# A change to a kernel

A Trainium2 kernel in raw Bass. Each change is traced through the code before it is run; then its result is given, and at the end why.

## The inputs

From the reference program:

~~~python
D_MODEL = 1024
BATCH = 1
SEQ = 512
DEPTH = 1
DEC_BATCH = 1
DEC_SEQ = 64
PAST_LEN = 512
CHUNK = 64
N_META = 16
EPS = 1e-6
ATT_HEADS = 8
ATT_KV_HEADS = 4
ATT_HEAD_DIM = 64
ATT_GROUP = ATT_HEADS // ATT_KV_HEADS
ATT_WIDTH = ATT_HEADS * ATT_HEAD_DIM
ATT_KV_WIDTH = ATT_KV_HEADS * ATT_HEAD_DIM
Q_BLOCK = 128
FORGET_BIAS_INIT = 3.0
HG_HEADS = 4
HG_KEY_DIM = 128
HG_VAL_DIM = 128
HG_KEY_WIDTH = HG_HEADS * HG_KEY_DIM
HG_VAL_WIDTH = HG_HEADS * HG_VAL_DIM
MIX_WIDTH = ATT_WIDTH + HG_VAL_WIDTH
IN_SPLITS = (ATT_WIDTH, ATT_KV_WIDTH, ATT_KV_WIDTH, ATT_HEADS,
             HG_KEY_WIDTH, HG_KEY_WIDTH, HG_VAL_WIDTH, HG_VAL_WIDTH)
IN_OFFSETS = tuple(int(o) for o in np.cumsum((0,) + IN_SPLITS))
IN_WIDTH = IN_OFFSETS[-1]
PEER_HEADS = 8
PEER_N_KEYS = 128
PEER_N_EXPERTS = PEER_N_KEYS * PEER_N_KEYS
PEER_TOPK = 16
PEER_HALF = 128
PEER_QUERY_DIM = 2 * PEER_HALF
PEER_TOKEN_BLOCK = 256
kernel_name = "fox_hgrn2_peer_streaming_step"
def setup_inputs(seed: int = 0) -> dict:
    key = jax.random.key(seed)
    ks = jax.random.split(key, 19)
    f32 = jnp.float32
    def nrm(k, shape, scale):
        return jax.random.normal(k, shape, f32) * scale
    return {
        "x_prompt": nrm(ks[0], (BATCH, SEQ, D_MODEL), 1.0),
        "x_sample": nrm(ks[1], (DEC_BATCH, DEC_SEQ, D_MODEL), 1.0),
        "cache_k": nrm(ks[2], (DEPTH, DEC_BATCH, PAST_LEN, ATT_KV_HEADS, ATT_HEAD_DIM), 1.0),
        "cache_v": nrm(ks[3], (DEPTH, DEC_BATCH, PAST_LEN, ATT_KV_HEADS, ATT_HEAD_DIM), 1.0),
        "cache_logf": jax.nn.log_sigmoid(FORGET_BIAS_INIT + nrm(ks[4], (DEPTH, DEC_BATCH, PAST_LEN, ATT_HEADS), 1.0)),
        "state_hgrn": nrm(ks[5], (DEPTH, DEC_BATCH, HG_HEADS, HG_KEY_DIM, HG_VAL_DIM), 0.5),
        "meta_tokens": nrm(ks[6], (N_META, D_MODEL), 1.0),
        "w_in": nrm(ks[7], (DEPTH, D_MODEL, IN_WIDTH), D_MODEL ** -0.5),
        "b_forget": FORGET_BIAS_INIT + nrm(ks[8], (DEPTH, ATT_HEADS), 0.1),
        "hg_lb_logits": nrm(ks[9], (DEPTH + 1, HG_KEY_WIDTH), 0.5),
        "hg_norm_gain": 1.0 + nrm(ks[10], (DEPTH, HG_VAL_WIDTH), 0.02),
        "w_out": nrm(ks[11], (DEPTH, MIX_WIDTH, D_MODEL), MIX_WIDTH ** -0.5),
        "norm1_gain": 1.0 + nrm(ks[12], (DEPTH, D_MODEL), 0.02),
        "norm2_gain": 1.0 + nrm(ks[13], (DEPTH, D_MODEL), 0.02),
        "peer_w_query": nrm(ks[14], (DEPTH, D_MODEL, PEER_HEADS * PEER_QUERY_DIM), D_MODEL ** -0.5),
        "peer_sub_keys": nrm(ks[15], (DEPTH, PEER_HEADS, 2, PEER_N_KEYS, PEER_HALF), PEER_HALF ** -0.5),
        "peer_expert_u": nrm(ks[16], (DEPTH, PEER_N_EXPERTS, D_MODEL), D_MODEL ** -0.5),
        "peer_expert_v": nrm(ks[17], (DEPTH, PEER_N_EXPERTS, D_MODEL), PEER_HEADS ** -0.5),
        "final_norm_gain": 1.0 + nrm(ks[18], (D_MODEL,), 0.02),
    }
def setup_inputs(seed=0):
    import zlib
    import numpy as np
    out = dict(_drawn_inputs(seed))
    spreads = {}
    factors = {'cache_logf': 10.075, 'hg_norm_gain': 3.152, 'final_norm_gain': 8.407, 'norm2_gain': 3.485}
    for name, (base, spread) in spreads.items():
        noise = np.random.default_rng([zlib.crc32(name.encode()), seed]).standard_normal(out[name].shape)
        drawn = base * np.exp(spread * noise) if base else spread * noise
        out[name] = __import__('jax').numpy.asarray(drawn.astype(out[name].dtype))
    for name, factor in factors.items():
        out[name] = (out[name] * factor).astype(out[name].dtype)
    return out
~~~

## The kernel

This version passes the check below. Parts that the changes do not touch are left out, as marked.

~~~python
from contextlib import ExitStack
import concourse.bass as bass
from concourse import mybir
F32 = mybir.dt.float32
I32 = mybir.dt.int32
U32 = mybir.dt.uint32
ALU = mybir.AluOpType
ACT = mybir.ActivationFunctionType
AX_X = mybir.AxisListType.X
P = 128
D = 1024
DC = D // P
EPS = 1e-6
N_META = 16
N_SAMPLE = 64
SEQ = 512
PAST = 512
TILES = 1 + SEQ // P
# ... lines 19 to 21 left out
HD = 64
HG = 4
HK = 128
HW = HG * HK
# ... lines 26 to 31 left out
PH = 8
NKEY = 128
TOPK = 16
SLOTS = PH * TOPK
GROUP = 16
S_GROUPS = SLOTS // 2 // GROUP
# ... lines 38 to 56 stand in the diff
          y_prompt, y_sample, new_k_prompt, new_v_prompt, new_logf_prompt, new_state_prompt,
          new_k_sample, new_v_sample, new_logf_sample, new_state_sample):
    with ExitStack() as ctx:
        def sb(name, shape, dt=F32):
            return ctx.enter_context(nc.sbuf_tensor(name, shape, dt))
        def sem(name):
            return ctx.enter_context(nc.semaphore(name))
        PA, PB, PC, PD = [ctx.enter_context(nc.psum_tensor(n, [P, D], F32)) for n in ("PA", "PB", "PC", "PD")]
        staged = nc.dram_tensor("staged", (TILES, P, ST_W), F32, kind="Internal").ap()
        x1_dram = nc.dram_tensor("x1_dram", (TILES, P, D), F32, kind="Internal").ap()
# ... lines 67 to 103 stand in the diff
        negmax = small[:, 48:56]
        psums = small[:, 56:64]
        carry = small[0:1, 64:72]
# ... lines 107 to 116 stand in the diff
        tk_idxf = lev[:, 2560:2816].rearrange("p (m k) -> p m k", k=TOPK)
        top_val = lev[:, 2816:2944].rearrange("p (h k) -> p h k", k=TOPK)
# ... lines 119 to 124 left out
        const_in, gain_in, final_gain_in, lb_in, hgain_in = (sem(n) for n in (
# ... lines 126 to 132 left out
        cleared, past_in, act_in, wq_in, x2_in, keys_in = (sem(n) for n in (
# ... lines 134 to 136 left out
        sc_done, sc_max, p_done, pt_done, pt_evac, o_done, att_done = (sem(n) for n in (
            "sc_done", "sc_max", "p_done", "pt_done", "pt_evac", "o_done", "att_done"))
        hg_in, hg_in_evac, lev_ready, lev_exp, lev_mul, ke_done, ke_evac = (sem(n) for n in (
            "hg_in", "hg_in_evac", "lev_ready", "lev_exp", "lev_mul", "ke_done", "ke_evac"))
        gram_done, at_ready, ho_done, ho_evac, st_done, st_new, mix_ready = (sem(n) for n in (
            "gram_done", "at_ready", "ho_done", "ho_evac", "st_done", "st_new", "mix_ready"))
        mixt_done, mixt_evac, out_done, x1_ready, h2_ready, x1_saved, h2t_done, h2t_evac = (sem(n) for n in (
# ... lines 144 to 156 stand in the diff
            past = [(P * b, P) for b in range(PAST // P)]
            return [(0, N_SAMPLE, k_sample, SAMPLE_KEYS, past + [(PAST, N_SAMPLE)]),
                    (META0, N_META, k_prompt, N_META, [(0, N_META)])]
        def value_rows(t, q0, block, n, g):
            cols = slice(HD * g, HD * (g + 1))
# ... lines 162 to 181 left out
        def ends(t):
            return [(0, 0, P, PB)] if t else [(1, 0, N_SAMPLE, PB), (0, META0, N_META, PD)]
        def ends_before(t):
# ... lines 185 to 196 stand in the diff
            sp.dma_start(lb[:, HW:2 * HW], hg_lb_logits[1].partition_broadcast(P)).then_inc(lb_in, 16)
            sp.dma_start(hgain[:, :], hg_norm_gain[0].partition_broadcast(P)).then_inc(hgain_in, 16)
            sp.wait_ge(x_clear, 1)
            sp.dma_start(xt[0:N_SAMPLE, :], x_sample[0]).then_inc(x_in, 16)
            sp.dma_start(xt[META0:META1, :], meta_tokens).then_inc(x_in, 16)
            for c in range(DC):
                sp.dma_start(w_in_sb[:, c, :], w_in[0, c * P:(c + 1) * P, :]).then_inc(w_in_in[c], 16)
            for t in range(TILES):
# ... lines 205 to 210 left out
                for of_sample, of_prompt, at, n in ((new_k_sample, new_k_prompt, SK, KV_W),
                                                    (new_v_sample, new_v_prompt, SV, KV_W),
                                                    (new_logf_sample, new_logf_prompt, SLF, HEADS)):
                    if t:
                        first = N_META + (t - 1) * P
                        sp.dma_start(of_prompt[first:first + P], act[:, at:at + n]).then_inc(stored, 16)
                    else:
                        sp.dma_start(of_sample, act[0:N_SAMPLE, at:at + n]).then_inc(stored, 16)
                        sp.dma_start(of_prompt[0:N_META], act[META0:META1, at:at + n]).then_inc(stored, 16)
# ... lines 220 to 227 stand in the diff
            for par in range(2):
# ... lines 229 to 235 left out
            sp.dma_start(v_pr[0:N_META, 0, :], staged[0, META0:META1, SV:SV + KV_W]).then_inc(past_in, 16)
            for t in range(1, TILES):
                sp.dma_start(v_pr[:, t, :], staged[t, :, SV:SV + KV_W]).then_inc(past_in, 16)
# ... lines 239 to 262 stand in the diff
                    for lo in (0, half):
                        sp.dma_start(idx_all[lo:lo + half, 0:half], idx_new[0:half, lo:lo + half]).then_inc(idx_in, 16)
                        sp.dma_start(gate_all[lo:lo + half, 0:half], gate_new[0:half, lo:lo + half]).then_inc(idx_in, 16)
# ... lines 266 to 279 stand in the diff
                sp.wait_ge(y_ready, t + 1)
                if t:
                    sp.dma_start(y_prompt[0, (t - 1) * P:t * P, :], x1_all[:, t * D:(t + 1) * D]).then_inc(y_saved, 16)
                else:
                    sp.dma_start(y_sample[0], x1_all[0:N_SAMPLE, 0:D]).then_inc(y_saved, 16)
            sp.wait_ge(y_saved, 16 * TILES)
# ... lines 286 to 304 stand in the diff
            def link(ins):
                steps[0] += 1
                ins.then_inc(act_step, 1)
                eng.wait_ge(act_step, steps[0])
            roots = [0]
            def inverse_root(n):
                roots[0] += 1
                eng.wait_ge(square_ready, roots[0])
                link(eng.activation(rstd[:, 0:n], ss[:, 0:n], ACT.Ln))
                eng.activation(rstd[:, 0:n], rstd[:, 0:n], ACT.Exp, scale=-0.5).then_inc(root_ready, 1)
# ... lines 315 to 351 left out
            for t in range(TILES):
# ... lines 353 to 405 left out
                eng.activation(rows_t[:, :], PA[:, :], ACT.Copy).then_inc(mixt_evac, 1)
                inverse_root(1)
                eng.wait_ge(h2t_done, t + 1)
                eng.activation(rows_t[:, :], PA[:, :], ACT.Copy).then_inc(h2t_evac, 1)
# ... lines 410 to 431 stand in the diff
            pe.wait_ge(const_in, 16)
# ... lines 433 to 460 left out
            for t in range(TILES):
# ... lines 462 to 502 left out
                def values(a, q, h):
# ... lines 504 to 507 left out
                    for i, (k0, k) in enumerate(blocks):
                        p0 = D * (a % 2) + k0
# ... lines 510 to 512 left out
                    for i, (k0, k) in enumerate(blocks):
                        at = D * (a % 2) + i * P
# ... lines 515 to 530 left out
                for h in range(HG):
                    cols = slice(h * HK, (h + 1) * HK)
# ... lines 533 to 544 left out
                def grams(h):
                    if h >= 2:
                        pe.wait_ge(at_ready, HG * t + h - 1)
                    psum = (PC, PA)[h % 2]
# ... lines 549 to 577 left out
                for c in range(DC):
                    last = pe.transpose(PA[:, c * P:(c + 1) * P], rows[:, c * P:(c + 1) * P], ident)
# ... lines 580 to 597 stand in the diff
                    for m in range(PH):
                        first = (n * PH + m) * P
# ... lines 600 to 602 left out
                    last.then_inc(pq_done, 1)
                pe.wait_ge(keys_in, 16 * (t + 1))
                pe.wait_ge(x1_ready, t + 1)
                for n, psum in enumerate((PA, PB)):
                    pe.wait_ge(pq_evac, 2 * t + n + 1)
                    for m in range(PH):
                        i = n * PH + m
# ... lines 610 to 626 stand in the diff
            def link(ins):
                steps[0] += 1
                ins.then_inc(dve_step, 1)
                eng.wait_ge(dve_step, steps[0])
            roots = [0]
            def inverse_root(n, width):
                roots[0] += 1
                x, y, z = ss[:, 0:n], rstd[:, 0:n], newton[:, 0:n]
                eng.tensor_scalar(x, x, 1.0 / width, EPS, ALU.mult, ALU.add).then_inc(square_ready, 1)
                eng.wait_ge(root_ready, roots[0])
                link(eng.tensor_tensor(z, y, y, ALU.mult))
                link(eng.tensor_tensor(z, z, x, ALU.mult))
                link(eng.tensor_scalar(z, z, -0.5, 1.5, ALU.mult, ALU.add))
                link(eng.tensor_tensor(y, y, z, ALU.mult))
            def mean_square(src, scratch):
# ... lines 642 to 647 stand in the diff
            eng.tensor_tensor(lb[:, HW:2 * HW], lb[:, HW:2 * HW], act[:, 0:HW], ALU.subtract).then_inc(lb_less, 1)
# ... lines 649 to 662 left out
            for t in range(TILES):
# ... lines 664 to 689 left out
                eng.tensor_tensor(act[:, SHG:SHG + 512], PD[:, 512:1024], w2[:, 1024:1536],
                                  ALU.mult).then_inc(staged_dve, 1)
# ... lines 692 to 694 left out
            eng.wait_ge(cleared, 3)
# ... lines 696 to 701 stand in the diff
                eng.wait_ge(cleared, 6)
                for par in range(2):
                    if t:
                        first = N_META + P * (t - 1)
                        eng.tensor_copy(k_prompt[0:HD, par:HEADS:2, first:first + P], turned).then_inc(k_ready, 1)
                    else:
                        link(eng.tensor_copy(k_sample[0:HD, par:HEADS:2, PAST:SAMPLE_KEYS], turned[:, :, 0:N_SAMPLE]))
                        eng.tensor_copy(k_prompt[0:HD, par:HEADS:2, 0:N_META],
                                        turned[:, :, META0:META1]).then_inc(k_ready, 1)
                for b, (_, _, n, keys, first, _, _) in enumerate(f_blocks(t)):
                    eng.wait_ge(f_done, f_before(t) + b + 1)
                    sums = PC[0:1, :].rearrange("p (h q) -> p h q", h=HEADS)
# ... lines 714 to 719 stand in the diff
                        eng.wait_ge(sc_done, a + 1)
                        psum = (PA, PB)[a % 2]
                        for k0 in ([n - m] if n // 512 == (n - m) // 512 or n <= 512 else [n - m, 512]):
                            k1 = 512 if (n > 512 and k0 < 512) else n
                            j = k0 - (n - m)
                            link(eng.tensor_tensor(psum[0:m, k0:k1], psum[0:m, k0:k1],
                                                   consts[0:m, C_MASK + j:C_MASK + j + k1 - k0], ALU.add))
                        link(eng.tensor_reduce(negmax[0:m, h:h + 1], psum[0:m, 0:n], AX_X, ALU.max))
# ... lines 728 to 738 stand in the diff
                                      psums[0:m, :].unsqueeze(2).to_broadcast([m, HEADS, HD]),
                                      ALU.mult).then_inc(att_done, 1)
                eng.wait_ge(hg_in_evac, 2 * (t + 1))
                sums = w1[:, 0:HW]
# ... lines 743 to 748 stand in the diff
# ... lines 749 to 752 left out
                for _, r0, n, _ in ends(t):
                    eng.tensor_tensor(to_end[:, :, r0:r0 + n],
# ... lines 755 to 760 stand in the diff
# ... lines 761 to 769 left out
                for i, (_, r0, n, _) in enumerate(ends(t)):
# ... lines 771 to 782 stand in the diff
                    eng.wait_ge(at_ready, HG * t + h + 1)
                for i, (which, _, _, psum) in enumerate(ends(t)):
                    eng.wait_ge(ho_done, HG * (t + 1))
                    eng.wait_ge(st_done, ends_before(t) + i + 1)
                    for h in range(HG):
                        s = state[:, which, h * HK:(h + 1) * HK]
# ... lines 789 to 818 stand in the diff
# ... lines 819 to 861 left out
                first = (S_GROUPS + T_GROUPS * (t - 1)) * GROUP
# ... lines 863 to 866 left out
# ... lines 867 to 918 stand in the diff
         ("new_logf_prompt", (N_META + SEQ, HEADS)), ("new_state_prompt", (HG, HK, HK)),
# ... lines 920 to 952 left out
    return tuple(np.asarray(got[n]).reshape(s) for (n, _), s in zip(_OUTS, shapes))
~~~

## The check

Each version is built for the chip and then run in the instruction-level simulator with its race detector on. The run must end, and the outputs must be finite and agree with the reference within bounds. A version can fail by a data race, a semaphore race, a deadlock, NaN or inf, wrong values, a read of memory that it has not written, or a refusal by the build. The simulator fills memory that was never written with NaN and refuses most reads of bytes that still belong to an earlier tile.

## Change 1, to the kernel above

~~~diff
--- before.py
+++ after.py
@@ -38,19 +38,22 @@
 T_GROUPS = SLOTS // GROUP
 GROUPS = S_GROUPS + (TILES - 1) * T_GROUPS
 RING_U = 8
-RING_V = 8
+DVE_SLOTS = [1, 4, 7, 9, 12, 15]
+PE_SLOTS = [j for j in range(GROUP) if j not in DVE_SLOTS]
+ND, NPE = len(DVE_SLOTS), len(PE_SLOTS)
+RING_S = 8
+WO_RING = 5
 LEVELS = [64, 32, 16, 8, 4, 2, 1]
 NL = len(LEVELS)
 NEG = -1e30
+DOTS_START, DOTS_HEAD, DOTS_STEP, DOTS_OUT = 10, 5, 6, 14
 SCALE = HD ** -0.5
 META0 = 64
 META1 = META0 + N_META
 PROMPT_KEYS = N_META + SEQ
 SAMPLE_KEYS = PAST + N_SAMPLE
-C_ID, C_FOLD, C_TRI, C_TRIS, C_MASK, C_LEV = 0, 128, 256, 384, 512, 640
-C_IOTA = C_LEV + (NL + 1) * P
-C_ONE = C_IOTA + TOPK
-C_W = C_ONE + P
+C_ID, C_FOLD, C_TRI, C_TRIS, C_MASK, C_ONE, C_IOTA = 0, 128, 256, 384, 512, 640, 768
+C_LEV = C_IOTA + TOPK
 def build(nc, x_prompt, x_sample, cache_kt, cache_v, cache_logf, state_hgrn, meta_tokens, w_in,
           b_forget, hg_lb_logits, hg_norm_gain, w_out, norm1_gain, norm2_gain, peer_w_query,
           sub_keys_t, peer_expert_u, peer_expert_v, final_norm_gain, constants,
@@ -67,37 +70,40 @@
         h2_dram = nc.dram_tensor("h2_dram", (TILES, P, D), F32, kind="Internal").ap()
         arena = sb("arena", [P, DC * IN_W])
         w_in_sb = arena[:, :].rearrange("p (c n) -> p c n", c=DC)
-        w_out_sb = arena[:, 0:DC * D].rearrange("p (c n) -> p c n", c=DC)
-        w_query_sb = arena[:, DC * D:DC * 3 * D].rearrange("p (c n) -> p c n", c=DC)
-        n_u, n_v = RING_U * D, RING_V * D
-        ring_u = arena[:, 0:n_u].rearrange("p (r n) -> p r n", r=RING_U)
-        ring_v = arena[:, n_u:n_u + n_v].rearrange("p (r n) -> p r n", r=RING_V)
-        h2_all = arena[:, n_u + n_v:n_u + n_v + TILES * D]
-        consts = sb("consts", [P, C_W])
+        w_query_sb = arena[:, 0:DC * 2 * D].rearrange("p (c n) -> p c n", c=DC)
+        ring_u = arena[:, 2 * DC * D:(2 * DC + RING_U) * D].rearrange("p (r n) -> p r n", r=RING_U)
+        ring_s = arena[:, 0:RING_S * D].rearrange("p (r n) -> p r n", r=RING_S)
+        ring_p = arena[:, 0:NPE * D].rearrange("p (r n) -> p r n", r=NPE)
+        ring_d = arena[:, NPE * D:(NPE + ND) * D].rearrange("p (r n) -> p r n", r=ND)
+        consts = sb("consts", [P, C_LEV])
+        level_masks = sb("level_masks", [P, (NL + 1) * P], mybir.dt.bfloat16)
         ident = consts[:, C_ID:C_ID + P]
-        tri_tile = [consts[:, C_TRIS:C_TRIS + P]] + [consts[:, C_TRI:C_TRI + P]] * (TILES - 1)
-        xt = sb("xt", [P, D])
         act = sb("act", [P, ST_W])
         keys_t = act[:, 0:2 * PH * NKEY]
         gain = sb("gain", [P, D])
         hgain = sb("hgain", [P, HW])
         idx_all = sb("idx_all", [P, GROUPS * GROUP], I32)
         gate_all = sb("gate_all", [P, GROUPS * GROUP])
+        dots_all = sb("dots_all", [P, GROUPS * GROUP])
+        h2 = sb("h2", [P, D])
         rows = sb("rows", [P, D])
         rows_t = sb("rows_t", [P, D])
         w1 = sb("w1", [P, 2048])
         w2 = sb("w2", [P, 2048])
+        xt = rows_t
+        xm = w2[:, D:2 * D]
         k_pr = sb("k_pr", [P, HEADS * PROMPT_KEYS])
         k_prompt = k_pr[:, :].rearrange("p (h k) -> p h k", h=HEADS)
         rows_t2 = [k_pr[:, 0:D], k_pr[:, D:2 * D]]
         lb = k_pr[:, 2 * D:2 * D + 2 * HW]
         lev = sb("lev", [P, TILES * D])
         k_sample = lev[:, 0:HEADS * SAMPLE_KEYS].rearrange("p (h k) -> p h k", h=HEADS)
+        w_out_sb = lev[:, :].rearrange("p (r n) -> p r n", r=WO_RING)
         x1_all = lev[:, :]
         qa = sb("qa", [P, D])
         v_pr = sb("v_pr", [P, TILES, KV_W])
         state = sb("state", [P, 2, HW])
-        small = sb("small", [P, 172])
+        small = sb("small", [P, 124])
         ss, rstd = small[:, 0:4], small[:, 4:8]
         b_fg = small[:, 8:16]
         fg_u, fg_a, fg_e, fg_l = (small[:, 16 + 8 * i:24 + 8 * i] for i in range(4))
@@ -107,10 +113,7 @@
         e_end = small[:, 72:80]
         cache_lf = small[:, 80:112]
         gsum = small[:, 112:120]
-        dots = small[:, 120:136]
-        wgt = small[:, 136:152]
-        acts = small[:, 152:168]
-        newton = small[:, 168:172]
+        newton = small[:, 120:124]
         tk_left = lev[:, 0:2048].rearrange("p (m n) -> p m n", n=NKEY)
         tk_val = lev[:, 2048:2304].rearrange("p (m k) -> p m k", k=TOPK)
         tk_idx = lev[:, 2304:2560].bitcast(U32).rearrange("p (m k) -> p m k", k=TOPK)
@@ -144,13 +147,18 @@
             "mixt_done", "mixt_evac", "out_done", "x1_ready", "h2_ready", "x1_saved", "h2t_done", "h2t_evac"))
         pq_done, pq_evac, ps_done, ps_read, less_max, gate_exp, top_done, idx_in = (sem(n) for n in (
             "pq_done", "pq_evac", "ps_done", "ps_read", "less_max", "gate_exp", "top_done", "idx_in"))
-        b_in, u_free, v_free, gelu_done, wgt_done, diag_done, y_done, y_added = (sem(n) for n in (
-            "b_in", "u_free", "v_free", "gelu_done", "wgt_done", "diag_done", "y_done", "y_added"))
+        b_in, u_free, s_free, p_free, d_free, gelu_done, wgt_done, diag_done, y_added = (sem(n) for n in (
+            "b_in", "u_free", "s_free", "p_free", "d_free", "gelu_done", "wgt_done", "diag_done", "y_added"))
+        masks_in, masks_ready, h2_copied, h2_doubled, wo_used, y_done = (sem(n) for n in (
+            "masks_in", "masks_ready", "h2_copied", "h2_doubled", "wo_used", "y_done"))
         y_ready, y_saved, state_saved = (sem(n) for n in ("y_ready", "y_saved", "state_saved"))
         square_ready, root_ready = sem("square_ready"), sem("root_ready")
         w_in_in = [sem(f"w_in_in{c}") for c in range(DC)]
         u_in = [sem(f"u_in{i}") for i in range(RING_U)]
-        v_in = [sem(f"v_in{i}") for i in range(RING_V)]
+        s_in = [sem(f"s_in{i}") for i in range(RING_S)]
+        p_in = [sem(f"p_in{i}") for i in range(NPE)]
+        d_in = [sem(f"d_in{i}") for i in range(ND)]
+        wo_in = [sem(f"wo_in{i}") for i in range(WO_RING)]
         def problems(t):
             if t:
                 return [(0, P, k_prompt, N_META + P * t, [(0, N_META)] + [(N_META + P * b, P) for b in range(t)])]
@@ -185,12 +193,16 @@
             return sum(len(ends(i)) for i in range(t))
         def stores_by(t):
             return 16 * (7 + 4 * t)
+        def columns_of(t):
+            first = (S_GROUPS + T_GROUPS * (t - 1)) * GROUP
+            return range(first, first + SLOTS) if t else range(SLOTS // 2)
         def halves(ap, n, m):
             return ap.rearrange("p (a two m) -> p a two m", two=2, m=m)
         block = ctx.enter_context(nc.Block())
         @block.sync
         def _(sp):
-            sp.dma_start(consts[:, :], constants).then_inc(const_in, 16)
+            sp.dma_start(consts[:, :], constants[:, 0:C_LEV]).then_inc(const_in, 16)
+            sp.dma_start(w1[:, 0:(NL + 1) * P], constants[:, C_LEV:C_LEV + (NL + 1) * P]).then_inc(masks_in, 16)
             sp.dma_start(gain[:, :], norm1_gain[0].partition_broadcast(P)).then_inc(gain_in, 16)
             sp.dma_start(b_fg, b_forget[0].partition_broadcast(P)).then_inc(lb_in, 16)
             sp.dma_start(lb[:, 0:HW], hg_lb_logits[0].partition_broadcast(P)).then_inc(lb_in, 16)
@@ -220,8 +232,6 @@
             sp.wait_ge(proj_done, 6 * TILES)
             sp.dma_start(gain[:, :], norm2_gain[0].partition_broadcast(P)).then_inc(gain_in, 16)
             for c in range(DC):
-                sp.dma_start(w_out_sb[:, c, :], w_out[0, c * P:(c + 1) * P, :]).then_inc(wq_in, 16)
-            for c in range(DC):
                 sp.dma_start(w_query_sb[:, c, :], peer_w_query[0, c * P:(c + 1) * P, :]).then_inc(wq_in, 16)
             sp.wait_ge(stored, stores_by(TILES - 1))
             sp.wait_ge(cleared, 6)
@@ -239,24 +249,34 @@
             for t in range(TILES):
                 if t:
                     sp.wait_ge(ps_done, t)
-                    sp.wait_ge(x1_saved, 32 * t)
                 sp.dma_start(act[:, :], staged[t]).then_inc(act_in, 16)
-                if t:
-                    sp.dma_start(xt[:, :], x_prompt[0, (t - 1) * P:t * P, :]).then_inc(x2_in, 16)
+                sp.wait_ge(at_ready, HG * (t + 1))
+                if t:
+                    sp.dma_start(xm, x_prompt[0, (t - 1) * P:t * P, :]).then_inc(x2_in, 16)
                 else:
-                    sp.dma_start(xt[0:N_SAMPLE, :], x_sample[0]).then_inc(x2_in, 16)
-                    sp.dma_start(xt[META0:META1, :], meta_tokens).then_inc(x2_in, 16)
+                    sp.dma_start(xm[0:N_SAMPLE, :], x_sample[0]).then_inc(x2_in, 16)
+                    sp.dma_start(xm[META0:META1, :], meta_tokens).then_inc(x2_in, 16)
+                def load_w_out(c):
+                    slot = c % WO_RING
+                    sp.dma_start(w_out_sb[:, slot, :], w_out[0, c * P:(c + 1) * P, :]).then_inc(wo_in[slot], 16)
+                sp.wait_ge(ho_done, HG * (t + 1))
+                for c in range(WO_RING):
+                    load_w_out(c)
                 sp.wait_ge(mix_ready, t + 1)
                 sp.wait_ge(st_done, ends_before(t + 1))
                 sp.dma_start(keys_t, sub_keys_t).then_inc(keys_in, 16)
+                for c in range(WO_RING, DC):
+                    sp.wait_ge(wo_used, DC * t + c - WO_RING + 1)
+                    load_w_out(c)
                 if t == 0:
                     sp.wait_ge(st_new, 1)
                     sp.dma_start(new_state_sample.rearrange("h k v -> k h v"),
                                  state[:, 1, :].rearrange("p (h v) -> p h v", h=HG)).then_inc(state_saved, 16)
                 sp.wait_ge(x1_ready, t + 1)
-                sp.dma_start(x1_dram[t], xt[:, :]).then_inc(x1_saved, 16)
-                sp.wait_ge(h2_ready, t + 1)
-                sp.dma_start(h2_dram[t], rows[:, :]).then_inc(x1_saved, 16)
+                sp.dma_start(x1_dram[t], xm).then_inc(x1_saved, 16)
+                if t == 0:
+                    sp.wait_ge(h2_copied, 1)
+                    sp.dma_start(h2[N_SAMPLE:P, :], rows[0:N_SAMPLE, :]).then_inc(h2_doubled, 16)
                 if t == 0:
                     sp.wait_ge(top_done, 1)
                     half = SLOTS // 2
@@ -266,14 +286,10 @@
             sp.wait_ge(st_new, ends_before(TILES))
             sp.dma_start(new_state_prompt.rearrange("h k v -> k h v"),
                          state[:, 0, :].rearrange("p (h v) -> p h v", h=HG)).then_inc(state_saved, 16)
-            sp.wait_ge(pq_done, 2 * TILES)
-            sp.wait_ge(x1_saved, 32 * TILES)
+            sp.wait_ge(h2_copied, TILES)
             sp.dma_start(rows[:, :], final_norm_gain.partition_broadcast(P)).then_inc(final_gain_in, 16)
-            for t in range(1, TILES):
-                sp.dma_start(h2_all[:, t * D:(t + 1) * D], h2_dram[t]).then_inc(b_in, 16)
-            for lo in (0, N_SAMPLE):
-                sp.dma_start(h2_all[lo:lo + N_SAMPLE, 0:D], h2_dram[0, 0:N_SAMPLE]).then_inc(b_in, 16)
             sp.wait_ge(top_done, TILES)
+            sp.wait_ge(x1_saved, 16 * TILES)
             for t in range(TILES):
                 sp.dma_start(x1_all[:, t * D:(t + 1) * D], x1_dram[t]).then_inc(b_in, 16)
             for t in range(TILES):
@@ -286,19 +302,37 @@
             sp.wait_ge(state_saved, 32)
         @block.gpsimd
         def _(pool):
+            def gather(k, table, slot, free, count, arrived):
+                pool.wait_ge(free, count)
+                pool.indirect_dma_start(slot, None, table[0],
+                                        bass.IndirectOffsetOnAxis(ap=idx_all[:, k:k + 1], axis=0)
+                                        ).then_inc(arrived, 16)
+            def gather_key(k):
+                gather(k, peer_expert_u, ring_u[:, k % RING_U, :], u_free, k + 1, u_in[k % RING_U])
+            last_keys = columns_of(TILES - 1)
+            for t in range(TILES - 1):
+                pool.wait_ge(top_done, t + 1)
+                if t == 0:
+                    pool.wait_ge(idx_in, 64)
+                for k in columns_of(t):
+                    gather_key(k)
             pool.wait_ge(top_done, TILES)
-            pool.wait_ge(idx_in, 64)
-            def gather(k, table, ring, depth, free, arrived):
-                pool.wait_ge(free, k + 1)
-                pool.indirect_dma_start(ring[:, k % depth, :], None, table[0],
-                                        bass.IndirectOffsetOnAxis(ap=idx_all[:, k:k + 1], axis=0)
-                                        ).then_inc(arrived[k % depth], 16)
-            for k in range(GROUP):
-                gather(k, peer_expert_u, ring_u, RING_U, u_free, u_in)
-            for k in range(GROUPS * GROUP):
-                if k + GROUP < GROUPS * GROUP:
-                    gather(k + GROUP, peer_expert_u, ring_u, RING_U, u_free, u_in)
-                gather(k, peer_expert_v, ring_v, RING_V, v_free, v_in)
+            for k in columns_of(0):
+                gather_key(last_keys[k])
+                gather(k, peer_expert_v, ring_s[:, k % RING_S, :], s_free, k + 1, s_in[k % RING_S])
+            pool.wait_ge(s_free, RING_S + len(columns_of(0)))
+            beside = list(last_keys)[len(columns_of(0)):]
+            for n in range(GROUPS - S_GROUPS):
+                for j in range(GROUP):
+                    k = (S_GROUPS + n) * GROUP + j
+                    if n * GROUP + j < len(beside):
+                        gather_key(beside[n * GROUP + j])
+                    if j in DVE_SLOTS:
+                        i = DVE_SLOTS.index(j)
+                        gather(k, peer_expert_v, ring_d[:, i, :], d_free, ND * n + i + 1, d_in[i])
+                    else:
+                        i = PE_SLOTS.index(j)
+                        gather(k, peer_expert_v, ring_p[:, i, :], p_free, NPE * n + i + 1, p_in[i])
         @block.scalar
         def _(eng):
             steps = [0]
@@ -410,22 +444,38 @@
                 for n, psum in enumerate((PC, PD)):
                     eng.wait_ge(pq_done, 2 * t + n + 1)
                     eng.activation(w1[:, D * n:D * (n + 1)], psum[:, :], ACT.Copy).then_inc(pq_evac, 1)
+                if t:
+                    eng.wait_ge(u_free, RING_U + columns_of(t)[0])
+                n = P if t else N_SAMPLE
+                eng.activation(h2[0:n, :], rows[0:n, :], ACT.Copy).then_inc(h2_copied, 1)
                 eng.wait_ge(less_max, t + 1)
                 eng.activation(gate_new, gate_new, ACT.Exp).then_inc(gate_exp, 1)
-            def group(n, base):
-                eng.wait_ge(u_free, n * GROUP + (RING_U + GROUP))
-                eng.activation(acts, dots, ACT.Gelu).then_inc(gelu_done, 1)
-                eng.wait_ge(wgt_done, n + 1)
-                eng.wait_ge(v_free, n * GROUP + RING_V)
-                for j in range(GROUP):
-                    eng.activation(w1[:, j * P:(j + 1) * P], base, ACT.Copy,
-                                   scale=wgt[:, j:j + 1]).then_inc(diag_done, 1)
-            eng.wait_ge(idx_in, 64)
-            with eng.Fori(0, S_GROUPS) as n:
-                group(n, consts[:, C_FOLD:C_FOLD + P])
-            with eng.Fori(S_GROUPS, GROUPS) as n:
-                group(n, ident)
-            for t in range(TILES):
+            last_first = columns_of(TILES - 1)[0]
+            eng.wait_ge(u_free, RING_U + last_first)
+            eng.activation(dots_all[:, 0:last_first], dots_all[:, 0:last_first], ACT.Gelu).then_inc(gelu_done, 1)
+            eng.wait_ge(wgt_done, 1)
+            eng.wait_ge(top_done, TILES)
+            for k in columns_of(0):
+                if k >= GROUP:
+                    eng.wait_ge(s_free, RING_S + k - GROUP + 1)
+                j = k % GROUP
+                eng.activation(w1[:, j * P:(j + 1) * P], consts[:, C_FOLD:C_FOLD + P], ACT.Copy,
+                               scale=dots_all[:, k:k + 1]).then_inc(diag_done, 1)
+            inverse_root(1)
+            eng.wait_ge(s_free, RING_S + len(columns_of(0)))
+            for t in range(1, TILES):
+                if t == TILES - 1:
+                    eng.wait_ge(u_free, RING_U + GROUPS * GROUP)
+                    eng.activation(dots_all[:, last_first:], dots_all[:, last_first:], ACT.Gelu).then_inc(gelu_done, 1)
+                    eng.wait_ge(wgt_done, 2)
+                first = (t - 1) * T_GROUPS
+                with eng.Fori(0, T_GROUPS // 2) as pair:
+                    for half in range(2):
+                        eng.wait_ge(p_free, pair * (2 * NPE) + (first + half) * NPE)
+                        for i, j in enumerate(PE_SLOTS):
+                            at = pair * (2 * GROUP) + ((S_GROUPS + first + half) * GROUP + j)
+                            eng.activation((w1, w2)[half][:, i * P:(i + 1) * P], ident, ACT.Copy,
+                                           scale=dots_all[:, bass.ds(at, 1)]).then_inc(diag_done, 1)
                 inverse_root(1)
         @block.tensor
         def _(pe):
@@ -580,18 +630,22 @@
                 last.then_inc(mixt_done, 1)
                 pe.wait_ge(mixt_evac, t + 1)
                 pe.wait_ge(st_new, ends_before(t + 1))
-                if t == 0:
-                    pe.wait_ge(wq_in, 16 * 2 * DC)
-                for half in range(2):
-                    for c in range(DC):
+                for c in range(DC):
+                    slot = c % WO_RING
+                    per_tile = len(range(slot, DC, WO_RING))
+                    pe.wait_ge(wo_in[slot], 16 * (per_tile * t + c // WO_RING + 1))
+                    for half in range(2):
                         last = pe.matmul(PB[:, half * 512:(half + 1) * 512], rows_t[:, c * P:(c + 1) * P],
-                                         w_out_sb[:, c, half * 512:(half + 1) * 512], start=(c == 0), stop=(c == DC - 1))
-                last.then_inc(out_done, 1)
+                                         w_out_sb[:, slot, half * 512:(half + 1) * 512],
+                                         start=(c == 0), stop=(c == DC - 1))
+                    last.then_inc(wo_used, 1)
                 pe.wait_ge(h2_ready, t + 1)
                 for c in range(DC):
                     last = pe.transpose(PA[:, c * P:(c + 1) * P], rows[:, c * P:(c + 1) * P], ident)
                 last.then_inc(h2t_done, 1)
                 pe.wait_ge(h2t_evac, t + 1)
+                if t == 0:
+                    pe.wait_ge(wq_in, 16 * DC)
                 for n, psum in enumerate((PC, PD)):
                     if n:
                         pe.wait_ge(ho_evac, t + 1)
@@ -610,17 +664,26 @@
                         last = pe.matmul(psum[:, m * NKEY:(m + 1) * NKEY], w1[:, i * P:(i + 1) * P],
                                          keys_t[:, i * NKEY:(i + 1) * NKEY], start=True, stop=True)
                 last.then_inc(ps_done, 1)
+            def weighted(psum, diag, value, first, last):
+                for half in range(2):
+                    ins = pe.matmul(psum[:, half * 512:(half + 1) * 512], diag,
+                                    value[:, half * 512:(half + 1) * 512], start=first, stop=last)
+                return ins
+            n_s = len(columns_of(0))
+            for k in columns_of(0):
+                pe.wait_ge(s_in[k % RING_S], 16 * (k // RING_S + 1))
+                pe.wait_ge(diag_done, k + 1)
+                j = k % GROUP
+                weighted(PC, w1[:, j * P:(j + 1) * P], ring_s[:, k % RING_S, :], k == 0, k == n_s - 1).then_inc(s_free, 1)
             pe.wait_ge(ps_read, TILES)
-            with pe.Fori(0, GROUPS) as n:
-                pe.wait_ge(y_added, n)
-                for j in range(GROUP):
-                    pe.wait_ge(v_in[j % RING_V], n * (16 * GROUP // RING_V) + 16 * (j // RING_V + 1))
-                    pe.wait_ge(diag_done, n * GROUP + (j + 1))
-                    for half in range(2):
-                        last = pe.matmul(PA[:, half * 512:(half + 1) * 512], w1[:, j * P:(j + 1) * P],
-                                         ring_v[:, j % RING_V, half * 512:(half + 1) * 512],
-                                         start=(j == 0), stop=(j == GROUP - 1))
-                    last.then_inc(v_free, 1)
+            with pe.Fori(0, (GROUPS - S_GROUPS) // 2) as pair:
+                for half in range(2):
+                    pe.wait_ge(y_added, pair * 2 + half)
+                    for i in range(NPE):
+                        pe.wait_ge(p_in[i], pair * 32 + 16 * (half + 1))
+                        pe.wait_ge(diag_done, pair * (2 * NPE) + (n_s + half * NPE + i + 1))
+                        weighted((PA, PB)[half], (w1, w2)[half][:, i * P:(i + 1) * P], ring_p[:, i, :],
+                                 i == 0, i == NPE - 1).then_inc(p_free, 1)
         @block.vector
         def _(eng):
             steps = [0]
@@ -642,6 +705,9 @@
                 link(eng.tensor_tensor_reduce(scratch, src, src, 1.0, 0.0, ALU.mult, ALU.add, ss[:, 0:1]))
                 inverse_root(1, D)
             eng.memset(xt[:, :], 0.0).then_inc(x_clear, 1)
+            eng.wait_ge(masks_in, 16)
+            eng.tensor_copy(level_masks[:, :], w1[:, 0:(NL + 1) * P]).then_inc(masks_ready, 1)
+            eng.wait_ge(masks_ready, 1)
             eng.wait_ge(lb_in, 48)
             link(eng.tensor_tensor(act[:, 0:HW], lb[:, 0:HW], lb[:, HW:2 * HW], ALU.max))
             link(eng.tensor_tensor(lb[:, 0:HW], lb[:, 0:HW], act[:, 0:HW], ALU.subtract))
@@ -696,6 +762,25 @@
             for buf, row in ((k_pr, 64), (lev, 64), (qa, 96)):
                 eng.memset(buf[row:row + 1, :], 1.0).then_inc(cleared, 1)
             link(eng.memset(state[:, 0, :], 0.0))
+            eng.sem_inc(u_free, RING_U)
+            taken = [0]
+            def dot(k, out, count):
+                slot = ring_u[:, k % RING_U, :]
+                eng.wait_ge(u_in[k % RING_U], count)
+                eng.scalar_tensor_tensor(out=slot, in0=slot, scalar=1.0, in1=h2[:, :], op0=ALU.mult,
+                                         op1=ALU.mult, accum_out=out).then_inc(u_free, 1)
+            def some_dots(t, share):
+                if t == 0:
+                    return
+                cols = columns_of(t - 1)
+                if taken[0] == cols[0]:
+                    eng.wait_ge(h2_copied, t)
+                    if t == 1:
+                        eng.wait_ge(h2_doubled, 16)
+                until = min(cols[-1] + 1, taken[0] + (share * len(cols)) // SLOTS)
+                for k in range(taken[0], until):
+                    dot(k, dots_all[:, k:k + 1], 16 * (k // RING_U + 1))
+                taken[0] = until
             for t in range(TILES):
                 eng.wait_ge(qk_turned, t + 1)
                 turned = PB[0:HD, 0:KV_HEADS * P].rearrange("p (g q) -> p g q", q=P)
@@ -714,6 +799,7 @@
                     eng.tensor_scalar(keys[96:97, :, first:first + n], sums[:, :, 0:n], -1.0, None,
                                       ALU.mult).then_inc(f_k, 1)
                     eng.tensor_copy(carry, sums[:, :, n - 1]).then_inc(f_k, 1)
+                some_dots(t, DOTS_START)
                 a = heads_before(t)
                 for n_q, (q0, m, _, n, _) in enumerate(problems(t)):
                     for h in range(HEADS):
@@ -728,11 +814,13 @@
                         eng.tensor_scalar(negmax[0:m, h:h + 1], negmax[0:m, h:h + 1], -1.0, None,
                                           ALU.mult).then_inc(sc_max, 1)
                         a += 1
+                        some_dots(t, DOTS_HEAD)
                     eng.wait_ge(p_done, a)
                     link(eng.reciprocal(psums[0:m, :], psums[0:m, :]))
                     eng.wait_ge(o_done, a)
                     if t and n_q == 0:
-                        eng.wait_ge(x1_saved, 32 * t)
+                        eng.wait_ge(h2_copied, t)
+                        eng.wait_ge(h2_doubled, 16)
                         eng.wait_ge(h2t_done, t)
                     eng.tensor_tensor(rows[q0:q0 + m, 0:HW].rearrange("p (h d) -> p h d", d=HD),
                                       PD[0:m, 0:HW].rearrange("p (h d) -> p h d", d=HD),
@@ -743,6 +831,8 @@
                 sums_h = sums.rearrange("p (h q) -> p h q", h=HG)
                 if t == 0:
                     link(eng.memset(lev[:, NL * HW:(NL + 1) * HW], 0.0))
+                if t == 1:
+                    eng.wait_ge(idx_in, 64)
                 for l in range(first_level(t), NL):
                     m = LEVELS[l]
                     out, src = halves(lev[:, l * HW:(l + 1) * HW], HW // (2 * m), m), halves(sums, HW // (2 * m), m)
@@ -755,6 +845,7 @@
                                       sums_h[:, :, r0 + n - 1:r0 + n].to_broadcast([P, HG, n]),
                                       sums_h[:, :, r0:r0 + n], ALU.subtract)
                 eng.tensor_copy(lev[:, (NL + 1) * HW:(NL + 2) * HW], sums).then_inc(lev_ready, 1)
+                some_dots(t, DOTS_STEP)
                 eng.wait_ge(lev_exp, t + 1)
                 queries, keys = w1[:, HW:2 * HW], w1[:, 2 * HW:3 * HW]
                 for l in range(first_level(t), NL):
@@ -771,12 +862,13 @@
                     link(eng.tensor_copy(e_end[:, HG * i:HG * (i + 1)],
                                          from_start.rearrange("p (h q) -> p h q", h=HG)[:, :, r0 + n - 1]))
                 eng.tensor_tensor(from_start, from_start, queries, ALU.mult).then_inc(lev_mul, 1)
+                some_dots(t, DOTS_STEP)
                 for h in range(HG):
                     eng.wait_ge(gram_done, HG * t + h + 1)
                     masked = w2[:, D:2 * D]
                     c0 = first_level(t) * P
                     link(eng.tensor_tensor(masked[:, c0:D], (PC, PA)[h % 2][:, c0:D],
-                                           consts[:, C_LEV + c0:C_LEV + D], ALU.mult))
+                                           level_masks[:, c0:D], ALU.mult))
                     eng.tensor_reduce(w1[:, D + HW + h * P:D + HW + (h + 1) * P],
                                       masked[:, c0:D].rearrange("p (l q) -> p q l", q=P),
                                       AX_X, ALU.add).then_inc(at_ready, 1)
@@ -789,30 +881,33 @@
                         last = eng.scalar_tensor_tensor(out=s, in0=s, scalar=e_end[:, HG * i + h:HG * i + h + 1],
                                                         in1=psum[:, h * HK:(h + 1) * HK], op0=ALU.mult, op1=ALU.add)
                     last.then_inc(st_new, 1)
+                some_dots(t, DOTS_STEP)
                 eng.wait_ge(ho_evac, t + 1)
                 eng.wait_ge(hgain_in, 16)
                 o = w1[:, 0:HW]
                 o_h = o.rearrange("p (h v) -> p h v", h=HG)
-                link(eng.tensor_tensor(w2[:, D:D + HW], o, o, ALU.mult))
-                link(eng.tensor_reduce(ss[:, 0:HG], w2[:, D:D + HW].rearrange("p (h v) -> p h v", h=HG), AX_X, ALU.add))
+                link(eng.tensor_tensor(w2[:, 0:HW], o, o, ALU.mult))
+                link(eng.tensor_reduce(ss[:, 0:HG], w2[:, 0:HW].rearrange("p (h v) -> p h v", h=HG), AX_X, ALU.add))
                 inverse_root(HG, HK)
                 link(eng.tensor_tensor(o_h, o_h, rstd[:, 0:HG].unsqueeze(2).to_broadcast([P, HG, HK]), ALU.mult))
                 link(eng.tensor_tensor(o, o, hgain[:, :], ALU.mult))
                 if t == 0:
                     link(eng.memset(rows[96:P, 0:HW], 0.0))
                 eng.tensor_tensor(rows[:, HW:2 * HW], o, act[:, SHG:SHG + HW], ALU.mult).then_inc(mix_ready, 1)
-                eng.wait_ge(out_done, t + 1)
+                some_dots(t, DOTS_OUT)
+                eng.wait_ge(wo_used, DC * (t + 1))
                 eng.wait_ge(x2_in, 16 * (t + 2))
-                eng.tensor_tensor(xt[:, :], xt[:, :], PB[:, :], ALU.add).then_inc(x1_ready, 1)
+                n = P if t else META1
+                eng.tensor_tensor(xm[0:n, :], xm[0:n, :], PB[0:n, :], ALU.add).then_inc(x1_ready, 1)
                 eng.wait_ge(x1_ready, t + 1)
-                mean_square(xt[:, :], w2[:, 0:D])
+                mean_square(xm, w2[:, 0:D])
                 eng.wait_ge(mixt_done, t + 1)
                 eng.wait_ge(gain_in, 32)
-                eng.scalar_tensor_tensor(out=rows[:, :], in0=xt[:, :], scalar=rstd[:, 0:1], in1=gain[:, :],
+                eng.scalar_tensor_tensor(out=rows[:, :], in0=xm, scalar=rstd[:, 0:1], in1=gain[:, :],
                                          op0=ALU.mult, op1=ALU.mult).then_inc(h2_ready, 1)
+                some_dots(t, SLOTS)
                 eng.wait_ge(ps_done, t + 1)
-                if t == 1:
-                    eng.wait_ge(idx_in, 64)
+                eng.wait_ge(x1_saved, 16 * (t + 1))
                 scores = [(PA, PB)[i // PH][:, (i % PH) * NKEY:(i % PH + 1) * NKEY] for i in range(2 * PH)]
                 def sixteen(values, left, val, idx, read=None):
                     n = len(values)
@@ -867,52 +962,71 @@
                 gates_to = gate_all[:, first:first + SLOTS].rearrange("p (h k) -> p h k", k=TOPK) if t else gates
                 eng.tensor_tensor(gates_to, gates, gsum.unsqueeze(2).to_broadcast([P, PH, TOPK]),
                                   ALU.mult).then_inc(top_done, 1)
-            eng.wait_ge(b_in, 16 * (2 * TILES + 1))
-            eng.wait_ge(final_gain_in, 16)
-            eng.sem_inc(u_free, RING_U)
-            eng.sem_inc(v_free, RING_V)
-            def tile_of(n):
-                return bass.ds(((n + (T_GROUPS - S_GROUPS)) // T_GROUPS) * D, D)
-            def dot(n, j):
-                eng.wait_ge(u_in[j % RING_U], n * (16 * GROUP // RING_U) + 16 * (j // RING_U + 1))
-                slot = ring_u[:, j % RING_U, :]
-                eng.scalar_tensor_tensor(out=slot, in0=slot, scalar=1.0, in1=h2_all[:, tile_of(n)],
-                                         op0=ALU.mult, op1=ALU.mult, accum_out=dots[:, j:j + 1]).then_inc(u_free, 1)
-            def add_values(n):
-                eng.wait_ge(v_free, n * GROUP + (RING_V + GROUP))
-                rows_n = x1_all[:, tile_of(n)]
-                eng.tensor_tensor(rows_n, rows_n, PA[:, :], ALU.add).then_inc(y_added, 1)
-            def weights(n):
-                eng.wait_ge(gelu_done, n + 1)
-                eng.wait_ge(diag_done, n * GROUP)
-                eng.tensor_tensor(wgt, acts, gate_all[:, bass.ds(n * GROUP, GROUP)], ALU.mult).then_inc(wgt_done, 1)
-            for j in range(GROUP):
-                dot(0, j)
-            weights(0)
-            with eng.Fori(1, GROUPS) as n:
-                for j in range(GROUP):
-                    dot(n, j)
-                weights(n)
-                add_values(n - 1)
-            add_values(GROUPS - 1)
-            eng.wait_ge(y_added, GROUPS)
-            for t in range(TILES):
+            eng.wait_ge(pq_done, 2 * TILES)
+            eng.sem_inc(s_free, RING_S)
+            last_first = columns_of(TILES - 1)[0]
+            def weights(n, first, end):
+                eng.wait_ge(gelu_done, n)
+                eng.tensor_tensor(dots_all[:, first:end], dots_all[:, first:end], gate_all[:, first:end],
+                                  ALU.mult).then_inc(wgt_done, 1)
+            def finish(t):
                 x1 = x1_all[:, t * D:(t + 1) * D]
-                mean_square(x1, w2[:, 0:D])
+                mean_square(x1, rows_t[:, :])
                 eng.scalar_tensor_tensor(out=x1, in0=x1, scalar=rstd[:, 0:1], in1=rows[:, :],
                                          op0=ALU.mult, op1=ALU.mult).then_inc(y_ready, 1)
+            weights(1, 0, last_first)
+            n_s = len(columns_of(0))
+            eng.wait_ge(h2_copied, TILES)
+            for k in range(last_first, last_first + n_s):
+                dot(k, dots_all[:, k:k + 1], 16 * (k // RING_U + 1))
+            eng.wait_ge(b_in, 16 * TILES)
+            eng.wait_ge(final_gain_in, 16)
+            eng.wait_ge(s_free, RING_S + n_s)
+            eng.sem_inc(p_free, NPE)
+            eng.sem_inc(d_free, ND)
+            eng.tensor_tensor(x1_all[:, 0:D], x1_all[:, 0:D], PC[:, :], ALU.add).then_inc(y_done, 1)
+            eng.wait_ge(y_done, 1)
+            finish(0)
+            for t in range(1, TILES):
+                x1 = x1_all[:, t * D:(t + 1) * D]
+                first = (t - 1) * T_GROUPS
+                def groups(p0, p1, with_dots):
+                    with eng.Fori(p0, p1) as pair:
+                        for half in range(2):
+                            if with_dots:
+                                for j in range(GROUP):
+                                    k = pair * (2 * GROUP) + (last_first + n_s + half * GROUP + j)
+                                    at = (n_s + half * GROUP + j) // RING_U
+                                    dot(j, dots_all[:, bass.ds(k, 1)],
+                                        pair * (32 * GROUP // RING_U) + 16 * (last_first // RING_U + at + 1))
+                            for i, j in enumerate(DVE_SLOTS):
+                                at = pair * (2 * GROUP) + ((S_GROUPS + first + half) * GROUP + j)
+                                eng.wait_ge(d_in[i], pair * 32 + 16 * (first + half + 1))
+                                eng.wait_ge(d_free, pair * (2 * ND) + (ND * (first + half + 1) + i))
+                                eng.scalar_tensor_tensor(out=x1, in0=ring_d[:, i, :], scalar=dots_all[:, bass.ds(at, 1)],
+                                                         in1=x1, op0=ALU.mult, op1=ALU.add).then_inc(d_free, 1)
+                            eng.wait_ge(d_free, pair * (2 * ND) + ND * (first + half + 2))
+                            eng.wait_ge(p_free, pair * (2 * NPE) + NPE * (first + half + 2))
+                            eng.tensor_tensor(x1, x1, (PA, PB)[half][:, :], ALU.add).then_inc(y_added, 1)
+                            eng.wait_ge(y_added, pair * 2 + (first + half + 1))
+                beside = (len(columns_of(TILES - 1)) - n_s) // (2 * GROUP)
+                if t == 1:
+                    groups(0, beside, True)
+                    groups(beside, T_GROUPS // 2, False)
+                    weights(2, last_first, GROUPS * GROUP)
+                else:
+                    groups(0, T_GROUPS // 2, False)
+                finish(t)
 def constant_columns():
     import numpy as np
     r = np.arange(P)
     s, t = r[:, None], r[None, :]
     upper = (s <= t)
     cols = [s == t, (s % N_SAMPLE == t) & (t < N_SAMPLE), upper, upper & (s // 64 == t // 64),
-            np.where(t <= s, 0.0, NEG)]
+            np.where(t <= s, 0.0, NEG), np.ones((P, P)), np.broadcast_to(np.arange(TOPK)[None, :], (P, TOPK))]
     for m in LEVELS:
         cols.append((s // (2 * m) == t // (2 * m)) & (s // m % 2 == 0) & (t // m % 2 == 1))
     cols.append(s == t)
-    cols.append(np.broadcast_to(np.arange(TOPK)[None, :], (P, TOPK)))
-    cols.append(np.ones((P, P)))
     return np.concatenate([np.asarray(c, np.float32) for c in cols], axis=1)
 _OUTS = [("y_prompt", (1, SEQ, D)), ("y_sample", (1, N_SAMPLE, D)),
          ("new_k_prompt", (N_META + SEQ, KV_W)), ("new_v_prompt", (N_META + SEQ, KV_W)),
~~~

### Trace

1. Hunks in order.
- Constants: RING_V goes. DVE_SLOTS (6) and PE_SLOTS (10) come in, with RING_S=8, WO_RING=5 and DOTS_*. The constant columns are reordered, and C_W and tri_tile go.
- Buffers: w_query_sb moves to arena 0:16D and ring_u to 16D:24D. ring_s, ring_p and ring_d lie over 0:16D. level_masks is bf16. dots_all and h2 are new, xt = rows_t, xm = w2[:, D:2D], and w_out_sb lies in lev.
- Semaphores: s_free, p_free, d_free, masks_*, h2_*, wo_used, s_in, p_in, d_in and wo_in.
- SP: mask load into w1, x load into xm after at_ready, streamed w_out, copy of rows into h2.
- Pool: key gathers per tile, then values by ring.
- ACT: h2 copy, gelu over dots_all in two parts, diagonals into w1/w2.
- PE: w_out ring, tile 0 values into PC, the rest into PA/PB.
- DVE: some_dots interleaved, then the tail with weights, groups and finish.
- Host: constant columns reordered.

2. Sizes. TILES=5, S_GROUPS=4, T_GROUPS=8, GROUPS=36, so there are 576 columns. The arena holds 8*3080=24640 columns and ring_u ends at 24576, inside it. SBUF change in bytes: consts 7232 becomes 3136+2048 (-2048), xt -4096, h2 +4096, dots_all +2304, small -192; net +64. ST_W is not printed, so the total cannot be formed. Growth is small.

3. Constants. Host order is id, fold, tri, tris, mask, ones (640), iota (768), levels (784). C_LEV = 768+16 = 784, which matches. The eight masks are 0/1, exact in bf16. DVE reads one PSUM and one SBUF input there, which is legal. Other uses of C_W or tri_tile would be in left-out lines.

4. Is w1 safe for the masks? DVE waits `masks_in` 16, copies, and waits masks_ready before its first normalisation, which the projections need. Any earlier ACT write of w1 is in left-out lines.

5. xm. Its load waits `at_ready, HG * (t + 1)`, after the last reduce of masked. The squares of o moved to w2[:, 0:HW], after the st_done and ho_evac waits. The x1_dram store is covered by `eng.wait_ge(x1_saved, 16 * (t + 1))` before the next tile. In tile 0 only rows 0:80 get PB added; rows 80 and up hold older w2 data and do not reach y_sample.

6. w_out ring. c=5,6,7 reuse slots 0,1,2 after wo_used reaches 8t+1, 8t+2, 8t+3. PE waits 16*(per_tile*t + c//5 + 1), with per_tile 2 for slots 0-2 and 1 for slots 3-4; the counts agree. The first loads into lev wait ho_done. Whether the st matmuls read lev is in left-out lines. PB's two halves are separate banks, each with its own start.

7. h2 and dots. At t=1 the 64 columns are taken 5, then 2 per head, then 3, 3, 3 and 7, and the rest by some_dots(t, SLOTS). Key gather k needs u_free >= k+1, so dot k-8 is done. ACT overwrites h2 for tile t only after u_free >= 8+columns_of(t)[0]: 72 for t=1, 456 for t=4. Those dots come before DVE's ps_done wait and depend only on the previous tile's gathers and its copies into h2, so no cycle there. rows is rewritten after `h2_copied, t` and `h2_doubled, 16`.

8. Tile 0 values. DVE adds 8 to s_free after pq_done 10. Pool's gather k=8 needs s_free 9, so PE has finished slot 0. ACT's diagonal k=16 needs 8+1, so PE has read diagonal 0. ring_p overlaps ring_s, but pool waits s_free 72 first.

9. The tail, run by hand. last_first = (4+24)*16 = 448. ACT waits u_free 456, applies gelu to columns 0:448, and gelu_done becomes 1. DVE runs `weights(1, 0, last_first)`, and wgt_done becomes 1. ACT makes 64 diagonals, then enters `inverse_root(1)`. DVE does dots 448..511, waits b_in and s_free 72, adds PC, and finish(0) supplies square_ready. ACT answers, so tile 0 passes.

10. Tile 1. ACT at t=1 skips `if t == TILES - 1:` (t=1, TILES-1=4). It runs the Fori of four pairs, each needing p_free from PE, and then meets `inverse_root(1)`, whose first line is `eng.wait_ge(square_ready, roots[0])`. That count is met only by the square_ready increment inside DVE's finish(1).

11. DVE at t=1: beside = (128-64)//32 = 2. `groups(0, 2, True)` takes dots 512..575, and `groups(2, 4, False)` follows. Next is `weights(2, last_first, GROUPS * GROUP)`, whose first line is `eng.wait_ge(gelu_done, n)` with n=2. finish(1) stands after it.

12. Who makes gelu_done reach 2? gelu_done is incremented in two printed places: once before the tile 0 diagonals, and once under `if t == TILES - 1:` in ACT's loop. The second comes only after ACT has passed inverse_root for t=1, 2 and 3. Could a left-out line raise it? The old increment in group() is removed and ACT's tail is fully printed. So ACT waits for finish(1)'s square_ready, and DVE waits before finish(1) for a gelu that ACT issues at t=4.

13. Can square_ready already be ahead? DVE raises it only in inverse_root, and each call then waits for root_ready, so the two engines' calls pair one for one. After finish(0) the counts are equal and ACT's next call needs one more. No slack exists. Neither wait depends on timing: each engine issues its own stream in order, so nothing later can overtake the blocked wait.

14. Remaining places. Ring counts in the groups: for t=1, first=0, pair=0, half=0, DVE waits d_in[i] 16 and d_free 6+i; the first d_free after sem_inc is 6. Pool's d gather for n=1, i=0 needs 7, so slot 0 has been used. PE waits y_added 0, then 1 for half 1, which DVE supplies after the PA add. The w1 diagonals for pair 1 wait p_free 20 = 10 + 10, the w2 diagonals 30 = 10 + 20. These progress through the four pairs of t=1, so the stop is reached after them.

15. Weighing. The unseen lines leave small doubts about lev and w1, which would be races met earlier. The certain fault is the circular wait at the end of tile 1: DVE in `weights(2, ...)` on gelu_done 2, ACT in `inverse_root(1)` on finish(1). It occurs on every schedule. The forecast is a deadlock.

Verdict before the run: it deadlocks (chance of passing: 3 in 100).

### Result

The version deadlocked.

~~~text
DeadlockException: Deadlock detected!
simulate(): machine quiescent with 25 timeline(s) still parked — deadlock:
  core 0 I-12925: parked on SemWait { wait: SyncWait { sync_type: semaphore, id: 178, ant_name: Some("gelu_done"), wait_mode: sem_ge_imm, wait_value: Some(2), wait_reg: None }, receive_overhead_ns: 7 }
  core 0 I-261: parked on SemWait { wait: SyncWait { sync_type: semaphore, id: 188, ant_name: Some("y_ready"), wait_mode: sem_ge_imm, wait_value: Some(2), wait_reg: None }, receive_overhead_ns: 0 }
  core 0 I-3417: parked on SemWait { wait: SyncWait { sync_type: semaphore, id: 176, ant_name: Some("p_free"), wait_mode: sem_ge_imm, wait_value: Some(91), wait_reg: None }, receive_overhead_ns: 8 }
[cut]
~~~

## Trying a fix

Steps 10 to 13 found it: I-12925 is parked on gelu_done 2, while Scalar's `if t == TILES - 1:` lies beyond tile 1's `inverse_root(1)`. Waits for y_ready 2 and p_free 91 (10 * 9 + 1, Pool) follow. Moving the gelu before that root also orders Vector's later weight reads.

~~~diff
--- before.py
+++ after.py
@@ -465,8 +465,4 @@
             eng.wait_ge(s_free, RING_S + len(columns_of(0)))
             for t in range(1, TILES):
-                if t == TILES - 1:
-                    eng.wait_ge(u_free, RING_U + GROUPS * GROUP)
-                    eng.activation(dots_all[:, last_first:], dots_all[:, last_first:], ACT.Gelu).then_inc(gelu_done, 1)
-                    eng.wait_ge(wgt_done, 2)
                 first = (t - 1) * T_GROUPS
                 with eng.Fori(0, T_GROUPS // 2) as pair:
@@ -477,4 +473,8 @@
                             eng.activation((w1, w2)[half][:, i * P:(i + 1) * P], ident, ACT.Copy,
                                            scale=dots_all[:, bass.ds(at, 1)]).then_inc(diag_done, 1)
+                if t == 1:
+                    eng.wait_ge(u_free, RING_U + GROUPS * GROUP)
+                    eng.activation(dots_all[:, last_first:], dots_all[:, last_first:], ACT.Gelu).then_inc(gelu_done, 1)
+                    eng.wait_ge(wgt_done, 2)
                 inverse_root(1)
         @block.tensor
~~~

Tile 1's diagonals are issued before the new wait, so its groups can finish all 576 dots and bring u_free to 584. The gelu then releases `weights(2, ...)`, and wgt_done 2 comes before the root exchange with finish(1). That exchange also orders Vector's reads of the weights in tile 4. No space or count changes. The ring counts hold through 32 groups; the remaining risk is a race or value error that the deadlock hid. Chance of passing: 88 in 100.

The patched version passed the check.

The run confirms that the cycle was the fault and that no second one the check sees lay behind it; the patched version was not run on a chip. The patch cures it and gives up no part of the change: Scalar would have waited there for `finish(1)` anyway. Another place to mend is Vector's `weights(2, ...)`, moved behind `finish(3)` with a wait on `wgt_done` 2.

## Why change 1 failed

The rule comes from the code and the message: each engine issues its stream in order, so a wait must not depend on an increment that stands behind a handshake which the waiting engine serves only later. Before the change, Scalar's `group` held the gelu, the wait for the weights and the diagonals, with no `inverse_root` between groups; the roots of the output tiles came after all of them. A chip would likely hang too (not run); the Trainium skill's page on debugging hangs lists unsatisfiable semaphore waits as a usual cause.

The trace in hindsight. The forecast of the trace was right, for the real cause. Steps 10 to 13 decided it: who raises `gelu_done` to 2, and whether `square_ready` could be ahead.

Step 10 is false in "each needing p_free from PE": pair 0 waits for 0 and 10, both met by DVE's `sem_inc` of 10; only pairs 1 to 3 need PE. Step 14's claim that the stop comes after tile 1's four pairs is borne out by the message.

Steps 4 and 6 left w1 and lev open on left-out lines. The patched version keeps those lines and passed, so the check found no fault there; that says nothing about the chip. The trace named no second fault, and the run showed none.

To carry over. When a step of a two-engine handshake is moved to stand among other handshakes of the two engines, list each engine's waits in issue order and check that the increment a wait needs is not issued behind another handshake that the waiting engine serves only later.
